# A change to a kernel

A Trainium2 kernel in raw Bass. Each change is traced through the code before it is run; then its result is given, and at the end why.

## The inputs

From the reference program:

~~~python
D_MODEL = 1024
BATCH = 1
SEQ = 256
DEPTH = 2
GRID_W = 64
CTX_LEN = 256
D_FF = 2816
FFN_RES = 0.5
N_MOD = 9
RMS_EPS = 1e-6
NA_HEADS = 8
NA_HEAD_DIM = 64
NA_WIDTH = NA_HEADS * NA_HEAD_DIM
NA_KH = 8
NA_KW = 16
SC_WIDTH = D_MODEL // 2
AB_IN = 3 * NA_WIDTH + 3 * SC_WIDTH
AB_OUT = NA_WIDTH + SC_WIDTH
HY_WIDTH = D_MODEL
HY_EMB = 33
HY_BANDS = (HY_EMB - 1) // 2
HY_FFN = 64
HY_TARGET = 1e-2
HY_FAST_PCT = 0.3
HY_SLOW_PCT = 1.5
N_EVEN = (DEPTH + 1) // 2
N_ODD = DEPTH // 2
kernel_name = 'hybrid_na_shortconv_hyena_dit'
_drawn_inputs = setup_inputs
def setup_inputs(seed: int = 0) -> dict:
    key = jax.random.key(seed)
    ks = jax.random.split(key, 26)
    f32 = jnp.float32
    nrm = lambda k, shape: jax.random.normal(k, shape, f32)
    lin = lambda k, shape, fan_in: nrm(k, shape) * fan_in ** -0.5
    return {
        'x': nrm(ks[0], (BATCH, SEQ, D_MODEL)),
        'c': nrm(ks[1], (BATCH, D_MODEL)),
        'ctx': nrm(ks[2], (BATCH, CTX_LEN, D_MODEL)),
        'c_ctx': nrm(ks[3], (D_MODEL,)),
        'w_mod': 0.5 * lin(ks[4], (DEPTH, D_MODEL, N_MOD * D_MODEL), D_MODEL),
        'b_mod': 0.02 * nrm(ks[5], (DEPTH, N_MOD * D_MODEL)),
        'norm_g': 1.0 + 0.05 * nrm(ks[6], (DEPTH, 6, D_MODEL)),
        'ffn_w_gate': lin(ks[7], (DEPTH, 2, D_MODEL, D_FF), D_MODEL),
        'ffn_w_up': lin(ks[8], (DEPTH, 2, D_MODEL, D_FF), D_MODEL),
        'ffn_w_down': lin(ks[9], (DEPTH, 2, D_FF, D_MODEL), D_FF),
        'ab_w_in': lin(ks[10], (N_EVEN, D_MODEL, AB_IN), D_MODEL),
        'na_rpb': 0.1 * nrm(ks[11], (N_EVEN, NA_HEADS, 2 * NA_KH - 1, 2 * NA_KW - 1)),
        'sc_conv_w': lin(ks[12], (N_EVEN, 3, SC_WIDTH), 3),
        'ab_w_out': lin(ks[13], (N_EVEN, AB_OUT, D_MODEL), AB_OUT),
        'hy_w_in': lin(ks[14], (N_ODD, D_MODEL, 3 * HY_WIDTH), D_MODEL),
        'hy_short_w': lin(ks[15], (N_ODD, 3, 3 * HY_WIDTH), 3),
        'hy_f_w1': lin(ks[16], (N_ODD, HY_EMB, HY_FFN), HY_EMB),
        'hy_f_b1': 0.02 * nrm(ks[17], (N_ODD, HY_FFN)),
        'hy_f_w2': lin(ks[18], (N_ODD, HY_FFN, HY_FFN), HY_FFN),
        'hy_f_b2': 0.02 * nrm(ks[19], (N_ODD, HY_FFN)),
        'hy_f_w3': lin(ks[20], (N_ODD, HY_FFN, HY_FFN), HY_FFN),
        'hy_f_b3': 0.02 * nrm(ks[21], (N_ODD, HY_FFN)),
        'hy_f_w4': lin(ks[22], (N_ODD, HY_FFN, 2 * HY_WIDTH), HY_FFN),
        'hy_sin_freq': 1.0 + 0.1 * nrm(ks[23], (N_ODD, HY_FFN)),
        'hy_bias': 0.5 * nrm(ks[24], (N_ODD, HY_WIDTH)),
        'hy_w_out': lin(ks[25], (N_ODD, HY_WIDTH, D_MODEL), HY_WIDTH),
    }
def setup_inputs(seed=0):
    import zlib
    import numpy as np
    out = dict(_drawn_inputs(seed))
    spreads = {}
    factors = {'na_rpb': 31.813,
     'hy_f_b1': 5.879,
     'hy_f_b2': 5.167,
     'hy_f_b3': 6.319,
     'ctx': 8.0,
     'c_ctx': 5.461}
    for name, (base, spread) in spreads.items():
        noise = np.random.default_rng([zlib.crc32(name.encode()), seed]).standard_normal(out[name].shape)
        drawn = base * np.exp(spread * noise) if base else spread * noise
        out[name] = __import__('jax').numpy.asarray(drawn.astype(out[name].dtype))
    for name, factor in factors.items():
        out[name] = (out[name] * factor).astype(out[name].dtype)
    return out
~~~

## The kernel

This version passes the check below. Parts that the changes do not touch are left out, as marked.

~~~python
import math
from contextlib import ExitStack
import numpy as np
import concourse.bass as bass
from concourse import mybir
F32 = mybir.dt.float32
F32R = mybir.dt.float32r
ACT = mybir.ActivationFunctionType
ALU = mybir.AluOpType
AX = mybir.AxisListType
P = 128
D = 1024
T = 256
KT = D // P
# ... lines 15 to 18 left out
DH = 64
# ... lines 20 to 26 left out
RING = 6
LEAD = 4
UNIT = 1024
PER_FFN = 3 * FT
U_CD = PER_FFN
U_AB = U_CD + FT
U_ABO = U_AB + 24
U_F2 = U_ABO + 8
U_HY = U_F2 + 2 * PER_FFN
U_HYO = U_HY + 24
U_F4 = U_HYO + 8
UNITS = U_F4 + PER_FFN
FFN_OF = [(0, 0), (0, 1), (1, 0), (1, 1)]
U_FFN = [0, U_F2, U_F2 + PER_FFN, U_F4]
Y_END = [U_CD, U_AB, U_F2, U_F2 + PER_FFN, U_HY, U_F4, UNITS]
# ... lines 42 to 44 left out
LAT, CTX = 0, 1
# ... lines 46 to 66 left out
COLS = COLS_AHEAD + [job for batch in BATCHES for job in batch]
BATCH_0 = [len(COLS_AHEAD) + sum(len(x) for x in BATCHES[:b]) for b in range(4)]
WIDE = max(len(x) for x in BATCHES)
POST, PRE = "post", "pre"
NORMS = [(PRE, 0, LAT, 0, 0, 1), (PRE, 0, CTX, 0, 0, 1),
# ... lines 72 to 74 left out
         (POST, 0, LAT, 5, 8, 0.5), (PRE, 1, LAT, 0, 0, 1),
         (POST, 1, LAT, 1, 2, 0.5), (PRE, 1, LAT, 2, 3, 4),
         (POST, 1, LAT, 3, 5, 1.0), (PRE, 1, LAT, 4, 6, 7),
         (POST, 1, LAT, 5, 8, 0.5)]
NTH = [sum(n[0] == NORMS[q][0] for n in NORMS[:q]) for q in range(len(NORMS))]
HI_ORDER = (2, 0, 1, 3, 6, 4, 5, 7)
# ... lines 81 to 86 stand in the diff
    return 10 + 4 * (NTH[q] - 2) + kt // 4 * 2 + kt % 2 + 1
def on_vector(q, kt):
    return q == 0 or kt // 2 % 2 == 0 and not (q == 1 and kt < 4)
def hi_count(q, kt):
    if q < 2:
        return 8 * (kt // 4) + 4 * q + (kt if q == 0 else HI_ORDER.index(kt)) % 4 + 1
    return 8 * NTH[q] + (kt if q in IN_PAIRS else HI_ORDER.index(kt)) + 1
def first_ready(stream, kt):
    return 8 * (kt // 4) + 4 * stream + kt % 4 + 1
def coef_count(q, kt):
    return 2 * (kt // 4) + q + 1 if q < 2 else NTH[q] + 3
def shift_count(q, kt):
    _, layer, stream, _, shift, _ = NORMS[q]
    return 2 * (kt // 4) + 2 if q < 2 else mod_count(layer, shift, stream)
S_NORM = 0
S_CONV = S_NORM + 96
S_SHORT = S_CONV + 12
# ... lines 104 to 115 left out
def mod_column(layer, block, stream, m):
    return 4 * COLS.index((layer, block, m // 4, stream)) + m % 4
# ... lines 118 to 123 left out
    return next(batch.index(job) for batch in BATCHES if job in batch)
def program(nc, wstream, wmod, cvec_in, bmod, gate_rows, small, x_in, ctx_in, rpb, mask_in, ident_in, turn_in, zfeat, fw1, fw2,
            fw3, fw4, fcols, window_in, dft_in, out):
    with ExitStack() as ctx:
        def sb(name, shape, dt=F32):
            return ctx.enter_context(nc.sbuf_tensor(name, shape, dt))
        def both(name, shape):
            with nc.sbuf_tensor(name, shape, F32) as plain:
                pass
            return plain, sb(name + "_r", shape, F32R)
        def ps(name, shape):
            return ctx.enter_context(nc.psum_tensor(name, shape, F32))
        def sem(name):
            return ctx.enter_context(nc.semaphore(name))
# ... lines 138 to 149 left out
        mod = sb("mod", [P, len(COLS) * 4])
# ... lines 151 to 154 left out
        sm = sb("sm", [P, S_COLS])
        coef = sb("coef", [P, len(NORMS), KT])
        pad = sb("pad", [P, 8])
        x_lat = sb("x_lat", [P, 2, D])
        wide_hi = sb("h_hi", [P, KT, 2 * T + 16], F32R)
        wide_lo = sb("h_lo", [P, KT, 2 * T + 16], F32R)
        both_hi, both_lo = (w[:, :, 0:2 * T].rearrange("p k (s t) -> p k s t", s=2) for w in (wide_hi, wide_lo))
        h_hi = [both_hi[:, :, s, :] for s in (LAT, CTX)]
        h_lo = [both_lo[:, :, s, :] for s in (LAT, CTX)]
        late_hi, late_lo = (w[:, :, 8:T + 8] for w in (wide_hi, wide_lo))
        m_hi, m_lo = (w[:, :, T + 8:2 * T + 8] for w in (wide_hi, wide_lo))
        def norm_h(q):
            return (h_hi[NORMS[q][2]], h_lo[NORMS[q][2]]) if q < 7 else (late_hi, late_lo)
        z, z_r = both("z", [P, KT, T])
        z_tok = z[:, :, :].rearrange("p (t a) b -> p t (a b)", t=2)
        ssum = sb("ssum", [P, 2 * len(NORMS)])
        root = sb("root", [P, 2 * len(NORMS)])
        rstd = sb("rstd", [P, 2 * len(NORMS)])
# ... lines 173 to 180 stand in the diff
        ident = sb("ident", [P, P])
        turn = sb("turn", [P, P])
        turn_r = sb("turn_r", [P, P], F32R)
        mask = sb("mask", [P, GRID_W])
        area, area_r = both("area", [P, 13312])
        at = [0]
# ... lines 187 to 199 left out
        bias = take(4, 2, T)
# ... lines 201 to 212 left out
        k_re = take(2, D)
        k_s = take(2, D)
        y_f = take(4, D)
        dft = take(8, T)
        x0 = take(KT, T)
        conv = take(4, T)
        q_both = area_r[:, q_at:q_at + 2 * D].rearrange("p (h q) -> p h q", h=HEADS)
# ... lines 220 to 226 stand in the diff
        sin_r = x0[:, 2, :]
        hid = x0[:, 3, :]
        zf = x0[:, 4, :]
        fw = x0[:, 5, :]
        fc = x0[:, 6, 0:4]
        p_f = y_f[:, 0:2, :]
        m_f = y_f[:, 2:4, :]
        w4 = k_re[:, :, :].rearrange("p a b -> p (a b)")
        w4_lo = area_r[:, 0:2 * D]
        w4_hi = spare_r[:, :, :].rearrange("p a b -> p (a b)")
        hid_at = 10 * D + 7 * T
# ... lines 238 to 243 left out
        gate_tile = {(0, 2, LAT): gate_2[0], (0, 2, CTX): gate_2[1], (0, 5, LAT): gate_keep[0], (0, 8, LAT): gate_keep[1],
# ... lines 245 to 247 left out
        acc = ps("acc", [P, 4, 512])
# ... lines 249 to 261 left out
        def y_tile(t):
            return acc[:, 2 * t:2 * t + 2, :].rearrange("p a b -> p (a b)")
        def columns_of(q, kt):
            bank = [gu[:, 0, :], gu[:, 1, :], mean_p[:, :], gu[:, 0, :]][kt // 2] if q == 3 else acc[:, kt // 2, :]
            return bank[:, (kt % 2) * T:(kt % 2) * T + T]
# ... lines 267 to 304 left out
        landed = [sem(f"unit_landed{i}") for i in range(RING)]
        hi_done, lo_done, pe_done = sem("hi_done"), sem("lo_done"), sem("pe_done")
        wm_landed = [sem("wm_landed0"), sem("wm_landed1")]
        gemv, colsum, mod_ready = sem("gemv_step"), sem("colsum_done"), sem("mod_ready")
        const_in, x_landed, ctx_landed, bias_in = sem("const_in"), sem("x_landed"), sem("ctx_landed"), [sem(f"bias_in{i}") for i in range(4)]
        filt_in, dft_landed = sem("filt_in"), sem("dft_landed")
        made = sem("constants_made")
        c_landed, ident_landed = sem("c_landed"), sem("ident_landed")
        ahead_landed = [sem(f"ahead_landed{n}") for n in range(AHEAD_CHUNKS)]
        ahead_hi, ahead_lo, ahead_used = sem("ahead_hi"), sem("ahead_lo"), sem("ahead_used")
        c_hi, c_lo, picked = sem("c_hi"), sem("c_lo"), sem("picked")
        row_out, cols_done = sem("row_out"), sem("cols_done")
        total_split, total_done = sem("total_hi_done"), sem("total_lo_done")
        gate_in = [sem(f"gate_in{i}") for i in range(6)]
        gate_free, gate_ready = sem("gate_bank_free"), sem("gate_ready")
        y_done, y_copied, xt_copied = sem("y_done"), sem("y_copied"), sem("xt_copied")
        cs_ready = sem("cs_ready")
# ... lines 322 to 328 stand in the diff
        soft_step = sem("soft_step")
        pt_done, pt_out, pv_done = sem("pt_done"), sem("pt_out"), sem("pv_done")
        masked, bias_hi, bias_ready, turn_made = sem("masked"), sem("bias_hi"), sem("bias_ready"), sem("turn_made")
        qk_lo, k_copied = sem("qk_lo"), sem("k_copied")
        m_half, m_ready = sem("m_hi_done"), sem("m_ready")
        hy_act, hy_step, u_ready = sem("hy_act"), sem("hy_step"), sem("u_ready")
        fp, fa, fd = sem("filter_pe"), sem("filter_act"), sem("filter_dve")
        tr_done, un_out, uf_done, yf_step = sem("tr_done"), sem("un_out"), sem("uf_done"), sem("yf_step")
        odd_out = sem("odd_out")
        out_hi, out_lo = sem("out_hi"), sem("out_lo")
        inv_done, inv_step = sem("inv_done"), sem("inv_step")
        stored = sem("stored")
        X = [x_lat, x_ctx]
        block = ctx.enter_context(nc.Block())
        @block.sync
        def _(sp):
            def load(u, phase):
                sp.dma_start(raw[:, phase % RING, :],
                             wstream[u] if isinstance(u, int) else
                             wstream[bass.ds(u, 1)].rearrange("a p n -> p (a n)")).then_inc(landed[phase % RING], 16)
# ... lines 349 to 378 left out
        def _(pool):
# ... lines 380 to 470 left out
        def _(a):
            def split_hi(u, phase):
                if isinstance(u, int):
                    a.wait_ge(landed[u % RING], 16 * (u // RING + 1))
                else:
                    a.wait_ge(landed[u.base % RING], u.i * 16 + 16 * (u.base // RING + 1))
                nc.scalar.activation(whi[:, phase % RING, :], raw[:, phase % RING, :], ACT.Copy).then_inc(hi_done, 1)
            def split(u):
                if u.base < UNITS or u.i is not None:
                    if u.i is None and u.base >= UNITS:
                        return
                    split_hi(u if u.i is not None else u.base, u.base)
            def load_table(func):
                i = tables[0]
                tables[0] += 1
                nc.scalar.activation(scrap[:, i:i + 1], eps[:, 0:1], func)
            tables = [0]
            def square(q, t):
                kind, _, stream, *_ = NORMS[q]
                src, junk = X[stream][:, t, :], z_tok[:, t, :]
                if q == 2:
                    a.wait_ge(y_copied, t + 1)
                    src, junk = z_tok[:, t, :], gu[:, :, :].rearrange("p a b -> p (a b)")
                elif kind == POST:
                    if t == 0:
                        a.wait_ge(y_done, NTH[q] + 1)
# ... lines 497 to 502 stand in the diff
                else:
                    a.wait_ge(x_upd, 2 * NTH[q - 1] + t + 1)
                i = 2 * q + t
                nc.scalar.activation(junk, src, ACT.Square, accum_out=ssum[:, i:i + 1]).then_inc(ss_done, 1)
                a.wait_ge(ss_done, i + 1)
                nc.scalar.activation(root[:, i:i + 1], ssum[:, i:i + 1], ACT.Sqrt, bias=eps[:, 0:1],
                                     scale=1.0 / D).then_inc(root_done, 1)
            def h_his(q, kts=HI_ORDER):
                p = NTH[q]
                _, layer, stream, _, shift, _ = NORMS[q]
                for kt in kts:
                    col = mod_column(layer, shift, stream, kt)
                    if on_vector(q, kt):
                        a.wait_ge(zt_done, scaled(q, kt))
                        nc.scalar.activation(norm_h(q)[0][:, kt, :], z[:, kt, :], ACT.Copy).then_inc(hh_done, 1)
                        continue
                    a.wait_ge(coef_done, coef_count(q, kt))
                    a.wait_ge(mod_ready, shift_count(q, kt))
                    if q == 1 and kt == kts[0]:
                        a.wait_ge(h_ready, first_ready(LAT, kt // 4 * 4 + 3))
                    a.wait_ge(hp_done, 4 * p + kt // 2 + 1)
                    nc.scalar.activation(z[:, kt, :], columns_of(q, kt), ACT.Identity, bias=mod[:, col:col + 1],
# ... lines 525 to 541 stand in the diff
                    a.wait_ge(colsum, j)
                nc.scalar.activation(total_hi[:, :], part[:, :], ACT.Copy).then_inc(total_split, 1)
            def gate_silu(n, s):
                nc.scalar.activation(gated[:, s, :], gu[:, s, 0:T], ACT.Silu).then_inc(silu_done, 1)
            def act_his(n, s):
                a.wait_ge(act_mul, n + 1)
                nc.scalar.activation(act_hi[:, s, :], act[:, s, :], ACT.Copy).then_inc(act_hi_done, 1)
            def ffn_turn(u, n, between={}, last=False, t=None, first=False):
                for k in range(6):
                    s = (k // 2) % 2
                    if k in (1, 3):
                        a.wait_ge(pe_done, at_unit(u, k + 1))
# ... lines 554 to 563 left out
            def context_his(ft, s, u):
                a.wait_ge(pe_done, at_unit(u, -1))
# ... lines 566 to 671 left out
            def take_out(idx):
                a.wait_ge(pe_done, U_AB + idx + 1)
                if idx < 4:
                    for h in (2 * idx, 2 * idx + 1):
                        ins = nc.scalar.activation(q_both[head_rows(h), h, :], unit_bank(idx)[head_rows(h), 0:T], ACT.Copy,
                                                   scale=DH ** -0.5)
# ... lines 678 to 705 left out
            def exps(h):
                for t in range(2):
# ... lines 708 to 711 left out
                    nc.scalar.activation(prob[:, i % 4, :], scores(i), ACT.Exp, bias=stats[:, i % 4, 1:2],
                                         accum_out=stats[:, i % 4, 2:3]).then_inc(p_exp, 1)
# ... lines 714 to 725 left out
            for h in range(HEADS):
# ... lines 727 to 738 left out
                if h in (1, 2):
                    for c in (2 * h - 2, 2 * h - 1):
                        a.wait_ge(conv_step, 5 * (c + 1))
                        nc.scalar.activation(m_hi[:, 4 + c, :], conv_b[:, c, :], ACT.Copy).then_inc(m_half, 1)
# ... lines 743 to 745 left out
            norms(6, (U_F2 + 2, U_F2 + 3))
# ... lines 747 to 750 left out
            def output_his():
                a.wait_ge(filt_in, 16 * 9)
                for c in range(2):
                    nc.scalar.activation(w4_hi[:, c * D:(c + 1) * D], w4[:, c * D:(c + 1) * D], ACT.Copy).then_inc(out_hi, 1)
                a.wait_ge(fa, 3)
                nc.scalar.activation(hid_both[0:HY_FFN, :], hid[0:HY_FFN, :], ACT.Copy).then_inc(out_hi, 1)
            def spectrum_out(i):
                half, what, w = SPECTRUM[i]
                cols = slice(half * 512, half * 512 + 512)
                a.wait_ge(fp, FP_DFT + i + 1)
# ... lines 761 to 774 stand in the diff
                                   + [lambda l=l: sine(l) for l in range(3)] + [output_his]))
            load_table(ACT.Sqrt)
            spectra_norms(8, U_FFN[2] + 2, 0)
            load_table(ACT.Silu)
            ffn(2, peeled=at_steps([ROWS_AT], [lambda: batch_rows(2)]))
            load_table(ACT.Sqrt)
            spectra_norms(10, U_HY + 2, 4)
            def mixed_hi(c):
                a.wait_ge(inv_step, c + 1)
                nc.scalar.activation(m_hi[:, c, :], conv[:, c % 4, :], ACT.Copy).then_inc(m_half, 1)
            for idx in range(24):
                j = hy_tile(idx)
                a.wait_ge(pe_done, U_HY + idx + 1)
                if 4 <= idx < 16:
                    a.wait_ge(hy_step, HY_STEPS(idx - 3 if idx % 2 == 0 else idx - 4))
                nc.scalar.activation(tap_buffer(idx), region(idx), ACT.Copy,
                                     scale=sm[:, S_SHORT + 24 + j:S_SHORT + 25 + j]).then_inc(hy_act, 1)
                split(Unit(U_HY + idx + LEAD))
                if idx in (TR_AT[0] + 1, TR_AT[1] + 1):
                    g = (TR_AT[0] + 1, TR_AT[1] + 1).index(idx)
                    a.wait_ge(tr_done, g + 1)
                    nc.scalar.activation(u_n[:, 0, g * 512:g * 512 + 512], job_p[:, :], ACT.Copy).then_inc(un_out, 1)
                    nc.scalar.activation(u_n[:, 1, g * 512:g * 512 + 512], mean_p[:, :], ACT.Copy).then_inc(un_out, 1)
# ... lines 798 to 817 left out
        def _(v):
            def split(u):
                if u.i is None and u.base >= UNITS:
                    return
                v.wait_ge(hi_done, at_unit(u, 1))
                nc.vector.tensor_tensor(wlo[:, u.base % RING, :], raw[:, u.base % RING, :],
                                        whi[:, u.base % RING, :].bitcast(F32), ALU.subtract).then_inc(lo_done, 1)
# ... lines 825 to 847 left out
            def gate_out(j, job):
                layer, block_, half, stream = job
# ... lines 850 to 872 left out
            def norm_coef(q):
                _, layer, stream, g, _, block_ = NORMS[q]
                gain = sm[:, S_NORM + (layer * 6 + g) * 8:S_NORM + (layer * 6 + g) * 8 + 8]
                v.wait_ge(mod_ready, mod_count(layer, block_, stream))
                t, n = first_col(layer, block_, stream), col_step(layer, block_, stream)
                cols = mod[:, 4 * t:4 * t + 4 * n + 4].rearrange("p (a b) -> p a b", b=4)[:, ::n, :]
                nc.vector.scalar_tensor_tensor(out=coef[:, NTH[q], :].rearrange("p (a b) -> p a b", a=2), in0=cols,
                                               scalar=1.0, in1=gain.rearrange("p (a b) -> p a b", a=2),
                                               op0=ALU.add, op1=ALU.mult).then_inc(coef_done, 1)
            def first_coef(q, half):
                _, layer, stream, g, _, block_ = NORMS[q]
                g0 = S_NORM + (layer * 6 + g) * 8 + 4 * half
                v.wait_ge(mod_ready, AHEAD_LOADS.index((block_, half)) + 1)
                t = COLS.index((layer, block_, half, stream))
                nc.vector.scalar_tensor_tensor(out=coef[:, NTH[q], 4 * half:4 * half + 4], in0=mod[:, 4 * t:4 * t + 4],
                                               scalar=1.0, in1=sm[:, g0:g0 + 4],
                                               op0=ALU.add, op1=ALU.mult).then_inc(coef_done, 1)
            def reciprocal(q, t):
                i = 2 * q + t
                v.wait_ge(root_done, i + 1)
                nc.vector.reciprocal(rstd[:, i:i + 1], root[:, i:i + 1]).then_inc(rstd_done, 1)
                v.wait_ge(rstd_done, i + 1)
            def scale(q, t, cols=slice(0, D)):
                _, layer, stream, _, block_, _ = NORMS[q]
                i = 2 * q + t
                src = (z_tok[:, t, :] if q == 2 else y_tile(t))[:, cols]
                n = max(k for k, job in enumerate(GATE_JOBS) if job[:2] == (layer, block_) and job[3] == stream) + 1
                v.wait_ge(gate_ready, n)
# ... lines 901 to 914 stand in the diff
                nc.vector.tensor_scalar(diag[:, t, :], ident[:, :], rstd[:, i:i + 1], None, ALU.mult).then_inc(diag_done, 1)
            def scale_columns(q, kt):
                p = NTH[q]
                _, layer, stream, _, shift, _ = NORMS[q]
                col = mod_column(layer, shift, stream, kt)
                v.wait_ge(coef_done, coef_count(q, kt))
                v.wait_ge(mod_ready, shift_count(q, kt))
                v.wait_ge(hp_done, 4 * p + kt // 2 + 1)
                nc.vector.tensor_scalar(z[:, kt, :], columns_of(q, kt), coef[:, p, kt:kt + 1], mod[:, col:col + 1],
                                        ALU.mult, ALU.add).then_inc(zt_done, 1)
# ... lines 925 to 940 stand in the diff
                h_lo_of(q, 1)
                h_lo_of(q, 2)
# ... lines 943 to 950 stand in the diff
                v.wait_ge(coef_done, coef_count(0, first))
                v.wait_ge(mod_ready, shift_count(0, first))
                for kt in range(first, first + 5):
                    if kt < first + 4:
                        col = mod_column(layer, shift, stream, kt)
                        v.wait_ge(xt_copied, kt // 2 + 1)
                        nc.vector.tensor_scalar(z[:, kt, :], z[:, kt, :], coef[:, 0, kt:kt + 1], mod[:, col:col + 1],
                                                ALU.mult, ALU.add).then_inc(zt_done, 1)
                    if kt > first:
                        v.wait_ge(hh_done, hi_count(0, kt - 1))
                        nc.vector.tensor_tensor(h_lo[stream][:, kt - 1, :], z[:, kt - 1, :],
                                                h_hi[stream][:, kt - 1, :].bitcast(F32), ALU.subtract).then_inc(h_ready, 1)
            def second_los(half):
                if half:
                    scale_columns(1, 4)
# ... lines 966 to 996 stand in the diff
            def act_los(n, na, s):
                v.wait_ge(act_hi_done, na + 1)
                v.wait_ge(act_mul, n + 1)
                nc.vector.tensor_tensor(act_lo[:, s, :], act[:, s, :], act_hi[:, s, :].bitcast(F32),
                                        ALU.subtract).then_inc(act_lo_done, 1)
            def ffn_turn(f, u, n, na, job, between={}, last=False, first=False):
                n0 = PAIR0[f]
                def ops(*kts):
                    if job is not None:
                        job_ops(job[0], job[2], kts)
                i = n - n0 if isinstance(n, int) else None
                before = JOBS[f][i // 2 - 1] if i is not None and 0 < i // 2 <= len(JOBS[f]) else None
# ... lines 1009 to 1283 left out
            H = slice(0, HY_FFN)
# ... lines 1285 to 1309 left out
            def filter_sums(i):
                th, half = i % 2, i // 2
# ... lines 1312 to 1354 left out
            def spectrum_product(g, step_):
                cols = slice(g * 512, g * 512 + 512)
                re, s_ = y_f[:, 0:2, cols], y_f[:, 2:4, cols]
                if step_ < 2:
                    v.wait_ge(uf_done, 2 * g + 2)
                    v.wait_ge(odd_out, g + 1)
                    nc.vector.tensor_tensor(u_f[:, step_, :, :], acc[:, 0:2, :], product_b(0),
                                            (ALU.add, ALU.subtract)[step_]).then_inc(yf_step, 1)
                elif step_ < 6:
                    v.wait_ge(yf_step, YF_STEPS * g + 2)
                    dst, part_, k_ = [(re, 0, k_re), (s_, 0, k_s), (product_b(0), 1, k_s), (product_b(1), 1, k_re)][step_ - 2]
                    nc.vector.tensor_tensor(dst, u_f[:, :, part_, :], k_[:, :, cols], ALU.mult).then_inc(yf_step, 1)
                else:
                    v.wait_ge(yf_step, YF_STEPS * g + step_ - 1)
                    dst = (re, s_)[step_ - 6]
                    nc.vector.tensor_tensor(dst, dst, product_b(step_ - 6), (ALU.subtract, ALU.add)[step_ - 6]).then_inc(yf_step, 1)
            for idx in range(24):
                taps(idx)
                split(Unit(U_HY + idx + LEAD))
# ... lines 1374 to 1379 left out
            for c in range(4, KT):
                for u in {4: (4, 5), 5: (6,), 6: (7,)}.get(c, ()):
                    split(Unit(U_HYO + u))
                inverse_out(c)
            for c in (4, 5):
                split(Unit(U_HYO + c + LEAD))
# ... lines 1386 to 1397 stand in the diff
                nc.tensor.matmul(out_, w_hi, x_hi, start=start, stop=False, skip_group_check=True)
                nc.tensor.matmul(out_, w_hi, x_lo, start=False, stop=False, skip_group_check=True)
                return nc.tensor.matmul(out_, w_lo, x_hi, start=False, stop=stop, skip_group_check=True)
            def wblock(u, kt):
                s = u.base % RING
                return whi[:, s, kt * P:(kt + 1) * P], wlo[:, s, kt * P:(kt + 1) * P]
            def column_unit(u, out_, xs, wait_h=None, last=True):
                pe.wait_ge(lo_done, at_unit(u, 1))
                for kt in range(KT):
                    if wait_h is not None:
                        pe.wait_ge(h_ready, wait_h + kt + 1)
                    ins = product(out_, *wblock(u, kt), xs[0][:, kt, :], xs[1][:, kt, :], kt == 0, kt == KT - 1)
                if last:
                    ins.then_inc(pe_done, 1)
# ... lines 1412 to 1429 left out
                    ins = nc.tensor.matmul(job_p[:, i * n:(i + 1) * n], row_sb[:, i * P:(i + 1) * P],
                                           turn[0:WIDE, GRID_W - WIDE:GRID_W - WIDE + n], start=True, stop=True)
                ins.then_inc(cols_done, 1)
            def norm_columns(q, t, kts=range(KT)):
                p = NTH[q]
                pe.wait_ge(diag_done, 2 * p + t + 1)
# ... lines 1436 to 1442 stand in the diff
                        ins = nc.tensor.matmul(columns_of(q, kt)[:, t * P:(t + 1) * P],
                                               X[NORMS[q][2]][:, t, kt * P:(kt + 1) * P], diag[:, t, :], start=True, stop=True)
                    if t == 1 and kt % 2:
                        ins.then_inc(hp_done, 1)
            def token_product(t, kt_first, kt_last, x_hi, x_lo, s, halves=range(2)):
                tok = slice(t * P, t * P + P)
                for half in halves:
                    cols = slice(half * 512, half * 512 + 512)
                    y = acc[:, 2 * t + half, :]
                    nc.tensor.matmul(y, x_hi[:, tok], whi[:, s, cols], start=kt_first, stop=False, skip_group_check=True)
                    nc.tensor.matmul(y, x_lo[:, tok], whi[:, s, cols], start=False, stop=False, skip_group_check=True)
                    ins = nc.tensor.matmul(y, x_hi[:, tok], wlo[:, s, cols], start=False, stop=kt_last, skip_group_check=True)
                return ins
            def down(uk, s, first, stop=False, copied=False):
                pe.wait_ge(lo_done, at_unit(uk, 1))
                for t in range(2):
                    if copied:
                        pe.wait_ge(y_copied, t + 1)
                    ins = token_product(t, first, stop, act_hi[:, s, :], act_lo[:, s, :], uk.base % RING)
                    if stop and t == 0:
                        ins.then_inc(y_done, 1)
                ins.then_inc(pe_done, 1)
            def last_downs(u, na):
                for t, s, halves in ((0, 0, (0, 1)), (1, 0, (0,)), (0, 1, (0, 1)), (1, 0, (1,)), (1, 1, (0, 1))):
                    if t == 0:
                        pe.wait_ge(lo_done, at_unit(u.plus(4 + s), 1))
                        pe.wait_ge(act_lo_done, na + (s + 1))
                    ins = token_product(t, False, s == 1, act_hi[:, s, :], act_lo[:, s, :], u.plus(4 + s).base % RING, halves)
                    if t == 0 and s == 1:
                        ins.then_inc(y_done, 1)
                    if t == 1 and halves[-1] == 1:
                        ins.then_inc(pe_done, 1)
            def first_units(us, outs, xs, wait_h):
                for u in us:
                    pe.wait_ge(lo_done, at_unit(u, 1))
                for n, (part_, kt) in enumerate(FIRST_STEPS):
                    if part_ == "hi":
                        pe.wait_ge(hh_done, wait_h + HI_ORDER.index(kt) + 1)
                    else:
                        pe.wait_ge(h_ready, wait_h + kt + 1)
                    for u, (out_, bank_first) in zip(us, outs):
                        w_hi, w_lo = wblock(u, kt)
                        if part_ == "hi":
# ... lines 1486 to 1488 left out
                        else:
                            last = n == len(FIRST_STEPS) - 1
                            ins = nc.tensor.matmul(out_, w_hi, xs[1][:, kt, :], start=False, stop=last, skip_group_check=True)
                            if last:
                                ins.then_inc(pe_done, 1)
            def ffn_turn(u, n, na, before, xs, first=False, wait_h=None, last=False, between={}):
                if first:
                    pe.wait_ge(act_mul, n - 1)
                    first_units([u, u.plus(1)], [(gu[:, 0, 0:T], True), (gu[:, 0, T:2 * T], False)], xs, wait_h)
# ... lines 1498 to 1718 left out
            def projected(u, kt, first, ready, spectra=None):
                pe.wait_ge(lo_done, u.base + 1)
                pe.wait_ge(m_ready, ready)
                for t in range(2):
                    if spectra is not None:
                        pe.wait_ge(yf_step, spectra[t])
                    ins = token_product(t, first, False, m_hi[:, kt, :], m_lo[:, kt, :], u.base % RING)
                ins.then_inc(pe_done, 1)
            def last_projected(u, kts, ready):
                for t in range(2):
                    for j, kt in enumerate(kts):
                        if t == 0:
                            pe.wait_ge(lo_done, u.base + j + 1)
                            pe.wait_ge(m_ready, ready + j)
                        ins = token_product(t, False, j == 1, m_hi[:, kt, :], m_lo[:, kt, :], u.plus(j).base % RING)
                        if t == 1:
                            ins.then_inc(pe_done, 1)
                    if t == 0:
                        ins.then_inc(y_done, 1)
            for j, kt in enumerate(AB_ORDER[:6]):
                projected(Unit(U_ABO + j), kt, j == 0, max(j + 1, 7))
            last_projected(Unit(U_ABO + 6), AB_ORDER[6:], 7)
            def norm_gap(q):
                keep_warm(WARM[0])
# ... lines 1743 to 1745 left out
            E = slice(0, HY_EMB)
            H = slice(0, HY_FFN)
            def filter_layer(l):
                if l == 0:
                    pe.wait_ge(filt_in, 16 * 9)
                    pe.wait_ge(gate_free, 8)
                    w, x_ = fw[E, 0:64], zf[E, :]
                else:
                    pe.wait_ge(fa, l)
                    w, x_ = fw[H, 64 * l:64 * l + 64], hid[H, :]
                nc.tensor.matmul(mean_p[H, 0:T], w, x_, start=True, stop=True).then_inc(fp, 1)
            def filter_out(i):
                th, half = i % 2, i // 2
                if i == 0:
                    pe.wait_ge(out_lo, 3)
                    pe.wait_ge(mod_ready, AHEAD + 2)
# ... lines 1762 to 1768 left out
            def spectrum(i):
                half, what, w = SPECTRUM[i]
                cols = slice(half * 512, half * 512 + 512)
                for th in range(2):
                    base, x_ = (0, p_f) if what == "re" else (2, m_f)
# ... lines 1774 to 1807 left out
            def u_spectrum(g, b):
# ... lines 1809 to 1812 left out
                th, base = [(0, 0), (1, 2), (1, 0), (0, 2)][b]
# ... lines 1814 to 1850 left out
class Unit:
    def __init__(self, base, i=None):
        self.base, self.i = base, i
    def plus(self, k):
        return Unit(self.base + k, self.i)
# ... lines 1856 to 1866 left out
SPECTRUM = [(half, what, w) for half in range(2) for what in ("re", "sine") for w in range(2)]
# ... lines 1868 to 1911 left out
    cols = {LAT: c.reshape(KT, P).T, CTX: c_ctx.reshape(KT, P).T}
# ... lines 1913 to 1966 left out
~~~

## The check

Each version is built for the chip and then run in the instruction-level simulator with its race detector on. The run must end, and the outputs must be finite and agree with the reference within bounds. A version can fail by a data race, a semaphore race, a deadlock, NaN or inf, wrong values, a read of memory that it has not written, or a refusal by the build. The simulator fills memory that was never written with NaN and refuses most reads of bytes that still belong to an earlier tile.

## Change 1, to the kernel above

~~~diff
--- before.py
+++ after.py
@@ -81,6 +81,10 @@
 FIRST_STEPS = (("hi", 2), ("hi", 0), ("lo", 0), ("hi", 1), ("lo", 1), ("lo", 2), ("hi", 3), ("lo", 3),
                ("hi", 6), ("hi", 4), ("lo", 4), ("hi", 5), ("lo", 5), ("lo", 6), ("hi", 7), ("lo", 7))
 IN_PAIRS = (3, 5)
+SCALED = (3, 5, 7, 9, 11, 13)
+LATE_STEPS = (("hi", 2), ("hi", 0), ("hi", 1), ("z", 2), ("hi", 3), ("z", 3),
+              ("hi", 6), ("hi", 4), ("z", 6), ("hi", 5), ("hi", 7), ("z", 7))
+LATE_Z = (2, 3, 6, 7)
 def scaled(q, kt):
     if q < 2:
         return 8 * q + (kt if q == 0 else kt % 4) + 1
@@ -173,8 +177,9 @@
         diag = sb("diag", [P, 2, P])
         gate_keep = [sb("gate_keep0", [P, D])[:, :], sb("gate_keep1", [P, D])[:, :]]
         ones_mat = sb("ones_mat", [P, P], F32R)
-        gated, gated_r = both("gated", [P, 2, T])
-        act, act_r = both("act", [P, 2, T])
+        gated_act, gated_act_r = both("gated_act", [P, 4, T])
+        gated, act = gated_act[:, 0:2, :], gated_act[:, 2:4, :]
+        square_out = gated_act[:, :, :].rearrange("p a b -> p (a b)")
         act_hi = sb("act_hi", [P, 2, T], F32R)
         act_lo = sb("act_lo", [P, 2, T], F32R)
         eps = sb("eps", [P, 1])
@@ -220,7 +225,7 @@
         k_both = wm_r
         k_lo_z = z_r[:, :, :].rearrange("p (j a) b -> p j (a b)", a=2)
         k_lo = [k_lo_z[:, h, :] for h in range(4)] + [part_r[:, :], row_r[:, :]] \
-            + [g[:, :, :].rearrange("p s t -> p (s t)") for g in (gated_r, act_r)]
+            + [g[:, :, :].rearrange("p s t -> p (s t)") for g in (gated_act_r[:, 0:2, :], gated_act_r[:, 2:4, :])]
         bias_slots = [area_r[:, o:o + D].rearrange("p (s t k) -> p s t k", s=2, t=2) for o in (q_at + 2 * D, D)]
         sin_a = x0[:, 0, :]
         sin_k = x0[:, 1, :]
@@ -322,7 +327,7 @@
         ss_done, root_done, rstd_done = sem("ssum_done"), sem("root_done"), sem("rstd_done")
         coef_done, z_done, x_upd = sem("coef_done"), sem("z_done"), sem("x_updated")
         diag_done, hp_done, zt_done = sem("diag_done"), sem("columns_done"), sem("zt_done")
-        hh_done, h_ready = sem("hh_done"), sem("h_ready")
+        hh_done, h_ready, late_z = sem("hh_done"), sem("h_ready"), sem("late_z")
         silu_done, act_mul, act_hi_done, act_lo_done = sem("silu_done"), sem("act_mul"), sem("act_hi_done"), sem("act_lo_done")
         proj_out, conv_step = sem("proj_out"), sem("conv_step")
         s_done, s_max, p_exp, p_norm = sem("s_done"), sem("s_max"), sem("p_exp"), sem("p_norm")
@@ -497,6 +502,8 @@
                     else:
                         a.wait_ge(pe_done, Y_END[NTH[q]])
                     src = y_tile(t)
+                    if q > 5:
+                        junk = square_out
                 elif q < 2:
                     a.wait_ge([x_landed, ctx_landed][q], 16)
                     junk = gu[:, :, :].rearrange("p a b -> p (a b)")
@@ -525,17 +532,34 @@
                                          scale=coef[:, p, kt:kt + 1])
                     nc.scalar.activation(norm_h(q)[0][:, kt, :], columns_of(q, kt), ACT.Identity, bias=mod[:, col:col + 1],
                                          scale=coef[:, p, kt:kt + 1]).then_inc(hh_done, 1)
+            def late_his(q):
+                p = NTH[q]
+                _, layer, stream, _, shift, _ = NORMS[q]
+                for what, kt in LATE_STEPS:
+                    col = mod_column(layer, shift, stream, kt)
+                    if kt not in LATE_Z:
+                        a.wait_ge(zt_done, scaled(q, kt))
+                        nc.scalar.activation(late_hi[:, kt, :], z[:, kt, :], ACT.Copy).then_inc(hh_done, 1)
+                    elif what == "hi":
+                        a.wait_ge(coef_done, coef_count(q, kt))
+                        a.wait_ge(mod_ready, shift_count(q, kt))
+                        a.wait_ge(hp_done, 4 * p + kt // 2 + 1)
+                        nc.scalar.activation(late_hi[:, kt, :], columns_of(q, kt), ACT.Identity, bias=mod[:, col:col + 1],
+                                             scale=coef[:, p, kt:kt + 1]).then_inc(hh_done, 1)
+                    else:
+                        nc.scalar.activation(z[:, kt, :], columns_of(q, kt), ACT.Identity, bias=mod[:, col:col + 1],
+                                             scale=coef[:, p, kt:kt + 1]).then_inc(late_z, 1)
             def norms(q, held):
                 square(q, 0)
-                square(q, 1)
                 for u in held[:1]:
                     split(Unit(u))
+                square(q, 1)
                 if q + 1 < len(NORMS):
                     square(q + 1, 0)
                     square(q + 1, 1)
                     for u in held[1:]:
                         split(Unit(u))
-                    h_his(q + 1)
+                    late_his(q + 1)
             def job_hi(j):
                 a.wait_ge(gemv, j * 8 + 8)
                 if not (isinstance(j, int) and j == 0):
@@ -761,14 +785,14 @@
                 nc.scalar.activation((k_re if what == "re" else k_s)[:, w, cols], spectrum_bank(i), ACT.Copy).then_inc(fa, 1)
             def spectra_norms(q, held, i):
                 square(q, 0)
+                split(Unit(held))
                 square(q, 1)
-                split(Unit(held))
                 square(q + 1, 0)
                 spectrum_out(i)
                 square(q + 1, 1)
                 spectrum_out(i + 1)
                 split(Unit(held + 1))
-                h_his(q + 1)
+                late_his(q + 1)
                 spectrum_out(i + 2)
                 spectrum_out(i + 3)
             ffn(1, peeled=at_steps([(6, 4)] + SINE_AT + [(7, 5)], [lambda: batch_rows(1)]
@@ -901,14 +925,14 @@
                 nc.vector.scalar_tensor_tensor(out=z_tok[:, t, cols], in0=src, scalar=rstd[:, i:i + 1],
                                                in1=gate_tile[layer, block_, stream][:, cols],
                                                op0=ALU.mult, op1=ALU.mult).then_inc(z_done, 1)
-            def add(q, t, cols=slice(0, D), nth=None):
-                v.wait_ge(z_done, (2 * NTH[q] + t if nth is None else nth) + 1)
-                x_ = X[NORMS[q][2]][:, t, cols]
-                nc.vector.tensor_tensor(x_, x_, z_tok[:, t, cols], ALU.add).then_inc(x_upd, 1)
+            def add(q, t):
+                v.wait_ge(z_done, 2 * NTH[q] + t + 1)
+                x_ = X[NORMS[q][2]][:, t, :]
+                nc.vector.tensor_tensor(x_, x_, z_tok[:, t, :], ALU.add).then_inc(x_upd, 1)
             def spread(q, t):
                 i = 2 * q + t
                 reciprocal(q, t)
-                if q in IN_PAIRS:
+                if q in SCALED:
                     nc.vector.tensor_scalar(spare[:, t, :], X[NORMS[q][2]][:, t, :], rstd[:, i:i + 1], None,
                                             ALU.mult).then_inc(diag_done, 1)
                     return
@@ -925,16 +949,17 @@
             def h_lo_of(q, kt):
                 hi, lo = norm_h(q)
                 v.wait_ge(hh_done, hi_count(q, kt))
+                if q > 5 and kt in LATE_Z:
+                    v.wait_ge(late_z, 4 * (NTH[q] - 4) + LATE_Z.index(kt) + 1)
                 nc.vector.tensor_tensor(lo[:, kt, :], z[:, kt, :], hi[:, kt, :].bitcast(F32),
                                         ALU.subtract).then_inc(h_ready, 1)
-            def h_los(q, kts=None):
-                if kts is not None:
-                    for kt in kts:
-                        if kt // 2 % 2 == 0:
-                            scale_columns(q, kt)
-                    for kt in kts:
-                        h_lo_of(q, kt)
-                    return
+            def h_los(q, kts):
+                for kt in kts:
+                    if kt // 2 % 2 == 0:
+                        scale_columns(q, kt)
+                for kt in kts:
+                    h_lo_of(q, kt)
+            def late_los(q, held):
                 scale_columns(q, 0)
                 scale_columns(q, 1)
                 h_lo_of(q, 0)
@@ -943,8 +968,12 @@
                 scale_columns(q, 4)
                 h_lo_of(q, 3)
                 scale_columns(q, 5)
-                for kt in range(4, KT):
-                    h_lo_of(q, kt)
+                h_lo_of(q, 4)
+                h_lo_of(q, 5)
+                split(Unit(held[0]))
+                h_lo_of(q, 6)
+                h_lo_of(q, 7)
+                split(Unit(held[1]))
             def first_los(half):
                 _, layer, stream, _, shift, _ = NORMS[0]
                 first = 4 * half
@@ -966,31 +995,31 @@
                     scale_columns(1, 5)
                 for kt in range(4 * half, 4 * half + 4):
                     h_lo_of(1, kt)
-            def times_gate(q, t, cols=slice(0, D)):
+            def times_gate(q, t):
                 _, layer, stream, _, block_, _ = NORMS[q]
                 n = max(k for k, job in enumerate(GATE_JOBS) if job[:2] == (layer, block_) and job[3] == stream) + 1
                 v.wait_ge(gate_ready, n)
-                v.wait_ge(ss_done, 2 * q + t + 1)
-                nc.vector.tensor_tensor(z_tok[:, t, cols], y_tile(t)[:, cols], gate_tile[layer, block_, stream][:, cols],
-                                        ALU.mult).then_inc(z_done, 1)
-            def add_scaled(q, t, cols=slice(0, D), nth=None):
+                if t == 0:
+                    v.wait_ge(y_done, NTH[q] + 1)
+                else:
+                    v.wait_ge(pe_done, Y_END[NTH[q]])
+                for cols in (slice(512, D), slice(0, 512)):
+                    nc.vector.tensor_tensor(z_tok[:, t, cols], y_tile(t)[:, cols], gate_tile[layer, block_, stream][:, cols],
+                                            ALU.mult).then_inc(z_done, 1)
+            def add_scaled(q, t, cols=slice(0, D)):
                 i = 2 * q + t
-                v.wait_ge(z_done, (2 * NTH[q] + t if nth is None else nth) + 1)
+                v.wait_ge(z_done, 4 * NTH[q] - 4 + 2 * t + 2)
                 x_ = X[NORMS[q][2]][:, t, cols]
                 nc.vector.scalar_tensor_tensor(out=x_, in0=z_tok[:, t, cols], scalar=rstd[:, i:i + 1], in1=x_,
                                                op0=ALU.mult, op1=ALU.add).then_inc(x_upd, 1)
-            def post(q):
+            def norms(q, held):
                 for t in range(2):
                     times_gate(q, t)
                     reciprocal(q, t)
                     add_scaled(q, t)
-            def norms(q, held):
-                post(q)
                 spread(q + 1, 0)
-                split(Unit(held[0]))
                 spread(q + 1, 1)
-                h_los(q + 1)
-                split(Unit(held[1]))
+                late_los(q + 1, held)
             def gate_up(n, s, dst):
                 v.wait_ge(silu_done, n + (1 - FT))
                 nc.vector.tensor_tensor(dst, gated[:, s, :], gu[:, s, T:2 * T], ALU.mult).then_inc(act_mul, 1)
@@ -1386,12 +1415,10 @@
             norms(12, (U_F4 + 2, U_F4 + 3))
             ffn(3)
             for t in range(2):
-                halves = [slice(0, 512), slice(512, D)]
-                for cols in halves:
-                    times_gate(14, t, cols)
+                times_gate(14, t)
                 reciprocal(14, t)
-                for half, cols in enumerate(halves):
-                    add_scaled(14, t, cols, 2 * 6 + 2 * t + half)
+                for cols in (slice(0, 512), slice(512, D)):
+                    add_scaled(14, t, cols)
         @block.tensor
         def _(pe):
             def product(out_, w_hi, w_lo, x_hi, x_lo, start, stop):
@@ -1436,7 +1463,7 @@
                 for kt in kts:
                     if q == 1 and t == 0 and kt % 2 == 0:
                         pe.wait_ge(xt_copied, kt // 2 + 1)
-                    if q in IN_PAIRS:
+                    if q in SCALED:
                         ins = nc.tensor.transpose(columns_of(q, kt)[:, t * P:(t + 1) * P], spare[:, t, kt * P:(kt + 1) * P],
                                                   ident[:, :])
                     else:
~~~

### Trace

**1. Hunks in order.**
- `SCALED`, `LATE_STEPS`, `LATE_Z`: new constants.
- `gated` and `act` become halves of `gated_act`, [P,4,T]; `square_out` flattens all four slots to [P,1024].
- `k_lo` slots 6 and 7 take slices of `gated_act_r`.
- New semaphore `late_z`.
- `square`: for POST with `q > 5`, junk moves from `z_tok[:, t, :]` to `square_out`.
- `late_his` added; ACT `norms` and `spectra_norms` split `held[0]` before `square(q, 1)`.
- `add` loses `cols` and `nth`; `spread` scales into `spare` for all of `SCALED`.
- `h_lo_of` also waits on `late_z`; `late_los` holds both DVE splits.
- `times_gate` drops the `ss_done` wait, waits `y_done`/`pe_done`, and writes two halves, bank 1 of the pair first.
- `add_scaled` gets a new `z_done` count; `post` is folded into `norms`; q=14 is rewritten.
- PE `norm_columns` transposes `spare` for `SCALED`.

**2. Layout.** The old pair was 2 × [P,2,T] fp32, 4 KiB per partition; `gated_act` is the same 4 KiB. `both` gives plain and F32R names to one place. Each `k_lo` slice is contiguous, 512 elements. The new names are access patterns sliced again, as `h_hi` already is. `square_out` has D = 1024 elements, matching `y_tile(t)`.

**3. Is `square_out` written while `gated` or `act` is read?** At q=8, `square(8, 0)` waits `y_done` ≥ NTH[8]+1 = 4. In `last_downs`, PE waits `act_lo_done, na + (s + 1)` for s=0 and s=1 before the matmul that increments `y_done`. DVE has then finished `act_los`, and earlier reads of `gated` with it. `act_his` is on ACT itself and feeds `act_lo_done` through `act_hi_done`. At q=6 the bytes are `k_lo` slots read by PE; `y_done` comes from `last_projected`, after the attention products. The t=0 and t=1 squares share the junk, and `a.wait_ge(ss_done, i + 1)` separates them. The next DVE write of `act` follows `silu_done`, later on ACT. All these uses are ordered.

**4. What did the removed `ss_done` wait protect?** It ordered `times_gate` after the square's write of `z_tok`; that write is gone for q=6..14. It also implied that y was complete. The new code states `y_done, NTH[q] + 1` for t=0 and `pe_done, Y_END[NTH[q]]` for t=1. For q=6 these are 3 and U_F2; for q=14, 7 and UNITS. Earlier ACT uses of `z` in a late PRE norm were collected by `h_lo_of` through `hh_done` and `late_z`. The PRE square's junk in `z_tok` precedes `root_done`, which `reciprocal` awaited.

**5. Can DVE and ACT now read one PSUM bank together?** Yes. At t=0 ACT reads `acc` banks 0 then 1, and DVE reads 1 then 0, with no semaphore between them. Neither writes, so the data has no ordering to lose. The Trainium skill's PSUM page counts read against read by ScalarE and VectorE in one bank and quadrant as a collision on silicon. The reversed halves reduce the overlap but do not exclude it: ACT takes about 570 ns to leave bank 0 and DVE about 660 ns to leave bank 1. Whether the simulator reports two reads is not settled by the printed lines. This stays open as the main risk.

**6. `z_done`.** The old q=14 base was 2*6 = 12, so every POST norm gave two and q=2 with q=4 gave four. From q=6 each t gives two.
- q=6: waits 4*2-4+2 = 6 and 8; base 4, reached exactly.
- q=8: waits 10 and 12; base 8.
- q=14: waits 22 and 24; base 4+16 = 20.

This needs q=4 to keep two increments through `scale`/`add`; its calls are left out. `x_upd` stays one per t, and two per t at q=14.

**7. `hh_done`, `late_z`, `zt_done`.** The "hi" order in `LATE_STEPS` is 2,0,1,3,6,4,5,7, equal to `HI_ORDER`, so `hi_count` holds. The "z" order is 2,3,6,7, equal to `LATE_Z`. q=7 has NTH 4, so waits run 1..4; q=9 gives 5..8; q=13 has NTH 7, giving 13..16. `scale_columns` runs 0,1,4,5, matching +1..+4 in `scaled`.

Does `h_lo_of` read `z[2]` early? Hi now precedes z, but the added `late_z` wait closes it. For kt 0 the producer is DVE, seen by ACT through `zt_done`.

**8. Could the late z read meet a PE rewrite of its bank?** ACT reads `acc[3]` for kt 7 after `hh_done`. PE's last entry of `FIRST_STEPS`, ("lo", 7), waits `h_ready`, raised after `late_z`. `down` comes later still. Bank use by hyena's `region` and by `spectrum_bank` is left out. In `columns_of`, DVE has banks 0 and 2, ACT banks 1 and 3.

**9. Deadlock in `late_los`?** DVE: scale 0,1; lo 0,1,2; scale 4; lo 3; scale 5; lo 4,5; split; lo 6,7; split. ACT's z2 needs hi1, which needs scale 1: done. z3 needs nothing from scale 4. hi4 needs scale 4 and hi5 needs scale 5; both precede lo 4. The DVE split needs ACT's split of `held[0]`, issued before `square(q, 1)`. The cycle does not form.

**10. Is ACT's earlier split safe for `whi`?** Held E+2 reuses the slot of E-4. In `last_downs` only E-2 and E-1 remain; in `last_projected` likewise. PE matmuls complete in program order, so the `y_done` awaited in `square(q, 0)` covers E-4. The split needs no unit that waits for `square(q, 1)`. DVE's `wlo` write comes after `pe_done` reached `Y_END`.

**11. `spare`.** `spread` writes it after `root_done`; PE transposes after `diag_done, 2 * p + t + 1`, whose counts are unchanged. The next overwrite follows `hp_done`, observed by ACT and returned through `hh_done`. `spare` also holds `w4_hi`, written in `output_his` during `ffn(1)` and read by filter products; q=7 comes before it. For q=9, `spectrum_out(0)` in the same gap suggests that the filter outputs precede, but their order is left out. Operands are fp32 SBUF with an fp32 `ident`, legal for a PE transpose into PSUM.

**12. End of q=14.** `times_gate` writes both halves, then `reciprocal` waits `root_done`, then two `add_scaled` calls run in the old half order, so `x_upd` keeps its meaning for the stores.

**13. Weighing.** Every printed count resolves and every removed wait has a replacement. The riskiest new access is `times_gate` beside `square` on `y_tile(t)`: the `z_tok` part is closed by `junk = square_out`, and what remains is two reads of one bank. Behind it stands `spare` at q=9. The forecast is a pass, with a bank conflict as the likeliest failure.

Verdict before the run: it passes the check (chance of passing: 66 in 100).

### Result

The version failed with a data race.

~~~text
PsumBankConflict: PSUM bank conflict (core 0): Activation READ(acc) and the earlier DVE READ(acc) both use PSUM bank 0, partitions 0-31, and nothing orders them: the earlier instruction is DVE instruction #685 and engine Activation is only synchronized with DVE instructions through #681.
Prior Instruction I-3758 : DVE TensorTensor out=[dt.float32@z_set:[[2048, 128], [1, 512]]] in=[dt.float32@acc_set:[[2048, 128], [1, 512]], dt.float32@gate_keep0_set:[[1024, 128], [1, 512]]] op=AluOpType.mult  update:S[z_done]++1
Current Instruction I-1369 : ACT Activation wait:S[y_done]>=3 out=[dt.float32@gated_act_set:[[1024, 128], [1, 1024]], dt.float32@ssum_set+12:[[30, 128], [1, 1]]] in=[dt.float32@acc_set:[[2048, 128], [1, 1024]], 0, 1, 0] func=ActivationFunctionType.Square  update:S[ssum_done]++1
~~~

## Trying a fix

Step 5 found this: at q=6, t=0, ACT's Square (`ss_done` at `ssum` element 12, wait `y_done` ≥ 3) and DVE's `gate_keep0` product both read bank 0. `times_gate` must again wait for that square through `ss_done`; placed there, the wait covers every late POST norm.

~~~diff
--- before.py
+++ after.py
@@ -1004,4 +1004,5 @@
                 else:
                     v.wait_ge(pe_done, Y_END[NTH[q]])
+                v.wait_ge(ss_done, 2 * q + t + 1)
                 for cols in (slice(512, D), slice(0, 512)):
                     nc.vector.tensor_tensor(z_tok[:, t, cols], y_tile(t)[:, cols], gate_tile[layer, block_, stream][:, cols],
~~~

ACT's square finishes its two banks before DVE reads them, for both t and for q=6 to 14. The count 2q+t+1 is the one that `square` raises, and the square needs nothing from this `times_gate`, so no cycle forms. Square t=1 uses banks 2 and 3, apart from DVE's t=0 pair. The remaining risk is a fault hidden behind this one: `spare` at q=9 to 13, whose other uses are partly left out, or the later `late_z` reads. Chance of passing: 80 in 100.

The patched version passed the check.

The pass confirms that ordering DVE's product after ACT's square removes the conflict, and that no fault hidden behind this one fails the check; the patched version was not run on a chip. The patch cures the fault by restoring the deleted wait. It gives up the overlap of the two engines on one `y_tile(t)`, so the reversed halves gain none there. The waits for `y_done` and `pe_done` in `times_gate` become redundant. The other parts of the change stay.

## Why change 1 failed

Two engines need ordering per PSUM bank and quadrant even when both only read; the message and the Trainium skill's PSUM page both show it. Before the change, `v.wait_ge(ss_done, 2 * q + t + 1)` kept DVE out until ACT had left both banks.

A chip is exposed too: the page measured ScalarE-read with VectorE-read raising `PSUM_COLLISION`, with wrong data when the streams overlap. Whether these two overlap on a chip is not run.

The trace in hindsight. Step 5 reached the pair and kept it open as the main risk, since whether the simulator reports two reads "is not settled". Its sentence "Neither writes, so the data has no ordering to lose" is false: the page cited there includes reads against reads and says that colliding reads return wrong data. The check fails any data race, and the run shows that it counts two unordered reads of one bank as one.

The step's own times point the same way. From a common start, ACT enters bank 1 at about 570 ns while DVE leaves it at about 660 ns, some 90 ns of overlap. Reversing the halves adds no semaphore.

Step 4 asked what the removed `ss_done` wait protected and named only `z_tok` and the completeness of y. It also kept DVE out of ACT's banks. Step 13's "every removed wait has a replacement" is therefore false: no replacement orders DVE after ACT.

The open concern about `spare` at q=9 is no separate failure in the check: the patched version leaves that code alone and passes.

To carry over. When a change removes a wait between engines or moves it to another count, list every TensorE, ScalarE and VectorE access to the same PSUM bank and quadrant that the old wait kept apart. Any two of them on different engines need an order, by one semaphore or a chain of them, even if both only read.
